# A change to a kernel

A Trainium2 kernel in raw Bass. Each change is traced through the code before it is run; then its result is given, and at the end why.

## The inputs

From the reference program:

~~~python
D_MODEL = 1024
BATCH = 1
SEQ = 256
DEPTH = 1
GLA_HEADS = 4
GLA_DK = D_MODEL // 16
GLA_DV = D_MODEL // 8
GLA_LOWRANK = 16
GLA_TAU = 16.0
GLA_CHUNK = 64
MOBA_HEADS = 4
MOBA_DH = 128
MOBA_BLOCK = 256
MOBA_TOPK = 3
MOBA_QCHUNK = 32
NUM_BUCKETS = 32
MAX_DISTANCE = 128
MAX_EXACT = NUM_BUCKETS // 2
D_FF = 2816
FFN_RES = 0.5
EPS = 1e-6
N_MOD = 9
GLA_QK_W = GLA_HEADS * GLA_DK
GLA_V_W = GLA_HEADS * GLA_DV
MOBA_W = MOBA_HEADS * MOBA_DH
IN_SIZES = (GLA_QK_W, GLA_QK_W, GLA_V_W, GLA_LOWRANK, GLA_V_W, MOBA_W, MOBA_W, MOBA_W, D_MODEL, D_MODEL)
IN_WIDTH = sum(IN_SIZES)
DEPTH_2 = 2
HEAD_DIM = 64
CONV_CH = 256
CONV_WIDTH = 3
HGRN_HEADS = 4
HGRN_DK = 64
HGRN_DV = 64
HGRN_QK = HGRN_HEADS * HGRN_DK
HGRN_WIDTH = HGRN_HEADS * HGRN_DV
CHUNK = 64
FOX_HEADS = 8
FOX_WIDTH = FOX_HEADS * HEAD_DIM
Q_BLOCK = 128
MIX_WIDTH = CONV_CH + HGRN_WIDTH + FOX_WIDTH
MIX_IN = sum(MIX_IN_SIZES)
MASK_VALUE = -1e30
_drawn_inputs = setup_inputs
def setup_inputs(seed=0):
    out = dict(first_inputs(seed))
    for name, value in second_inputs(seed + 1).items():
        if name != "x":
            out[name + "_2"] = value
    return out
def setup_inputs(seed=0):
    import zlib
    import numpy as np
    out = dict(_drawn_inputs(seed))
    spreads = {}
    factors = {'b_ada': 4.005,
     'norm_ff1': 4.383,
     'norm_mix': 2.799,
     'b_gla_lr': 5.848,
     'gla_norm': 6.442,
     'norm_ff2': 4.536,
     'ffn1_norm_2': 3.597,
     'hgrn_out_gain_2': 8.0,
     'fox_q_gain_2': 8.0,
     'fox_k_gain_2': 8.0,
     'ffn2_norm_2': 5.39}
    for name, (base, spread) in spreads.items():
        noise = np.random.default_rng([zlib.crc32(name.encode()), seed]).standard_normal(out[name].shape)
        drawn = base * np.exp(spread * noise) if base else spread * noise
        out[name] = __import__('jax').numpy.asarray(drawn.astype(out[name].dtype))
    for name, factor in factors.items():
        out[name] = (out[name] * factor).astype(out[name].dtype)
    return out
~~~

## The kernel

This version passes the check below. Parts that the changes do not touch are left out, as marked.

~~~python
from contextlib import ExitStack
import concourse.bass as bass
from concourse import mybir
import numpy as np
F32 = mybir.dt.float32
F32R = mybir.dt.float32r
U8 = mybir.dt.uint8
ALU = mybir.AluOpType
ACT = mybir.ActivationFunctionType
AX_X = mybir.AxisListType.X
P = 128
T = 256
TT = T // P
D = 1024
# ... lines 15 to 24 left out
PIECE = D
# ... lines 26 to 31 left out
TAU = 16.0
GLA_CHUNKS = [("lq", 0, "f"), ("lk", 256, "f"), ("lv0", 512, "t"), ("lv1", 768, "t"),
              ("aq0", 1552, "f"), ("aq1", 1808, "f"), ("ak0", 2064, "f"), ("ak1", 2320, "f"),
              ("av0", 2576, "t"), ("av1", 2832, "t"), ("g0", 1040, "f"), ("g2", 1296, "f")] + \
             [(f"g{4 + 2 * i}", 3088 + 256 * i, "f") for i in range(8)]
MIX_CHUNKS = [("g8", 1024, "f"), ("lq", 768, "f"), ("aq0", 1792, "f"), ("aq1", 2048, "f"),
              ("ak0", 2304, "f"), ("ak1", 2560, "f"), ("av0", 2816, "t"), ("g4", 0, "f"), ("av1", 3072, "t"),
              ("g6", 512, "f"), ("g12", 256, "f"), ("lv0", 1280, "t"), ("g0", 1536, "f")]
GLR_AT, GLR_N = 1024, 16
FF_AT, FF_N = 3328, 8
IN_CHUNKS = [GLA_CHUNKS, MIX_CHUNKS, MIX_CHUNKS]
ATT_HEADS = [4, 8, 8]
ATT_DH = [128, 64, 64]
# ... lines 45 to 50 stand in the diff
    def add(name, counts):
        first[name] = len(cols)
        cols.extend(counts)
    def ffn(i):
        add(f"up{i}", [SLOT] * KF)
        add(f"down{i}", [KF // 2 * P] * (2 * KD))
    ffn(0)
    add("in0", [SLOT] * len(GLA_CHUNKS))
    add("branch", [KD * P] * KD)
    add("out0", [SLOT] * 4)
    ffn(1)
    for layer in (1, 2):
        ffn(2 * layer)
        add(f"in{layer}", [SLOT] * len(MIX_CHUNKS))
        add(f"out{layer}", [SLOT] * 4)
# ... lines 66 to 92 left out
C_IDENT, C_ANTI, C_HEAD, C_CAUSAL = 0, 128, 256, 384
C_N = 512
def shape_constants():
    c = np.zeros((P, C_N), np.float32)
    i = np.arange(P)
    c[:, C_IDENT:C_IDENT + P] = np.eye(P)
# ... lines 99 to 118 left out
def build(nc, a, out):
    with ExitStack() as ctx:
        ctx.enter_context(nc.allow_non_contiguous_dma(reason="two vectors of a few elements"))
        def sb(name, shape, dt=F32):
            return ctx.enter_context(nc.sbuf_tensor(name, shape, dt))
        def sem(name):
            return ctx.enter_context(nc.semaphore(name))
        raw = sb("raw", [P, RING, SLOT])
        early = ExitStack()
        ada_first = early.enter_context(nc.sbuf_tensor("ada_first", [P, 2 * RING, SLOT], F32))
        early.close()
# ... lines 130 to 144 left out
        place_of_in_turn = ExitStack()
        mix_lo = place_of_in_turn.enter_context(nc.sbuf_tensor("mix_lo", [P, KD, T], F32R))
        place_of_in_turn.close()
        in_turn = sb("in_turn", [P, 2 * PIECE])
        ada_raw = in_turn[:].rearrange("p (a c) -> p a c", a=2)
        qz = in_turn[:].rearrange("p (a t) -> p a t", t=T)
        const = sb("const", [P, C_N])
        ones = sb("ones", [P, P])
        vec_a = sb("vec_a", [P, P])
        vec_b = sb("vec_b", [P, P])
        c_act = sb("c_act", [P, KD])
        mod = sb("mod", [P, ADA])
        gain = sb("gain", [P, 3, KD])
        half = sb("half", [P, 2 * KD])
        eps = sb("eps", [P, 1])
# ... lines 160 to 168 stand in the diff
        gain_f = sb("gain_f", [P, KD])
        wlr = sb("wlr", [P, KD, GLR_N])
        wlr_gain = sb("wlr_gain", [P, KD, GLR_N])
        ws = sb("ws", [P, 2, 2])
        wff = sb("wff", [P, 2, KD, FF_N])
# ... lines 174 to 180 stand in the diff
        lbt = sb("lbt", [P, 12])
        st_max = sb("st_max", [P, 2, 8])
        scratch = nc.dram_tensor("bias_by_distance", [4, 384], F32)
        intra = sb("intra", [P, 8, P])
        level_mask = sb("level_mask", [P, len(LEVELS) - 1, P], U8)
        toe = sb("toe", [P, 4, T])
        toe_row = toe[0:4, 0:2].rearrange("p a t -> p (a t)")[:, 0:384]
        sumsq_f, sq_f = toe[:, 0:2], toe[:, 2:4]
        rstd_f = toe[:, 1]
        qk_sq = toe
        second = ExitStack()
        ada_second = second.enter_context(nc.sbuf_tensor("ada_second", [P, KD, 2, D // 2], F32))
        second.close()
        def ada_half(half_, k):
            if half_:
                return ada_second[:, k]
            at = (2, 3, RING + 2, RING + 3)[k // 2]
            return ada_first[:, at, k % 2 * D:(k % 2 + 1) * D].rearrange("p (a c) -> p a c", a=2)
        hidden = ExitStack()
        hhi = hidden.enter_context(nc.sbuf_tensor("hhi", [P, KF, T], F32R))
        hlo = hidden.enter_context(nc.sbuf_tensor("hlo", [P, KF, T], F32R))
        hidden.close()
        lv = sb("lv", [P, TT, 512])
        place_of_aq_ak = ExitStack()
        mix_hi = place_of_aq_ak.enter_context(nc.sbuf_tensor("mix_hi", [P, KD, T], F32R))
        place_of_aq_ak.close()
        aq = sb("aq", [P, 4, T])
        ak = sb("ak", [P, 4, T])
        av = sb("av", [P, TT, 512])
        gat = sb("gat", [P, 20, T])
        lq, lk = gat[:, 16:18], gat[:, 18:20]
        mask_in = gat[:, 16:20].rearrange("p a t -> p (a t)")
        early_sum = [toe[:].rearrange("p (a b) t -> p a (b t)", a=2), intra[:].rearrange("p (a b) c -> p a (b c)", a=2)]
        piece_sums = [intra[:].rearrange("p a c -> p (a c)")] * 5 + [gat[:, 12:16].rearrange("p a t -> p (a t)")] * 2
# ... lines 215 to 217 left out
        cross = sb("cross", [P, 4, P])
        prob = sb("prob", [P, 384])
        prob_t = sb("prob_t", [P, 384])
        f_gate, f_log1p = [cross[0:8, 2 * i:2 * i + 2].rearrange("p a c -> p (a c)") for i in range(2)]
        negc = prob_t[0:8, 0:T]
        accs = ctx.enter_context(nc.psum_tensor("accs", [P, 1024], F32))
        psum = [ctx.enter_context(nc.psum_tensor(f"bank{i}", [P, 512], F32)) for i in range(2)]
        wide = ctx.enter_context(nc.psum_tensor("wide", [P, 1024], F32))
        ps_score = ctx.enter_context(nc.psum_tensor("ps_score", [P, 512], F32))
        ps_turn = ctx.enter_context(nc.psum_tensor("ps_turn", [P, 512], F32))
        acc = [accs[:, 0:512], accs[:, 512:1024]]
        ps_stat, ps_mod = psum
        def bank_pair(t):
            return (accs, wide)[t % 2][:].rearrange("p (a c) -> p a c", a=2)
        merged_hi = [hhi[:, (0, 2, 12, 14)[kk]:(0, 2, 12, 14)[kk] + 2] for kk in range(4)]
        merged_lo = [(hhi, hlo)[kk // 2][:, 16 + 2 * (kk % 2):18 + 2 * (kk % 2)] for kk in range(4)]
        ident = const[:, C_IDENT:C_IDENT + P]
# ... lines 235 to 242 stand in the diff
        chunk_used = sem("chunk_used")
        evacuated = sem("evacuated")
        silu_ready = sem("silu_ready")
        hid_ready = sem("hid_ready")
        hhi_ready = sem("hhi_ready")
        hlo_ready = sem("hlo_ready")
        ada_landed = [sem(f"ada_landed{i}") for i in range(2)]
        early_landed = [sem(f"early_landed{i}") for i in range(2 * KD)]
        early_mod = sem("early_mod")
        early_step = sem("early_step")
        masks_in, later, intra_clear = sem("masks_in"), sem("later"), sem("intra_clear")
        wff_ready = sem("wff_ready")
# ... lines 255 to 282 left out
        conv_ready, qz_clear = sem("conv_ready"), sem("qz_clear")
        lin_mixed = sem("lin_mixed")
        stat_f, rms_f, mean_f = sem("stat_f"), sem("rms_f"), sem("mean_f")
        normed = sem("normed")
        lk_ready = sem("lk_ready")
        l_ready = sem("l_ready")
        kexp_in, kexp_out = sem("kexp_in"), sem("kexp_out")
        diffs, decays = sem("diffs"), sem("decays")
        xqk_ready, level_ready, level_taken = sem("xqk_ready"), sem("level_ready"), sem("level_taken")
        lin_ready, lin_taken = sem("lin_ready"), sem("lin_taken")
        lin_sq, lin_stat, lin_rms = sem("lin_sq"), sem("lin_stat"), sem("lin_rms")
        gate_sig = sem("gate_sig")
        f_ready, f_taken, f_log, negc_ready = sem("f_ready"), sem("f_taken"), sem("f_log"), sem("negc_ready")
        scores_ready, max_ready, exp_ready = sem("scores_ready"), sem("max_ready"), sem("exp_ready")
        prob_ready, prob_turned, prob_t_ready = sem("prob_ready"), sem("prob_turned"), sem("prob_t_ready")
# ... lines 298 to 303 stand in the diff
        A_C, A_FF1, A_MIX, A_FF2, A_FIN, A_ADA = 0, 8, 16, 24, 32, 40
        A_GLAN, A_BGL, A_HG, A_FQ, A_FK = 112, 113, 115, 117, 119
        B_FF1, B_MIX, B_FF2, B_LB, B_CONV = 0, 16, 32, 48, 52
        A_ROWS, B_ROWS = 121, 64
        def rows(ap):
            return ap.rearrange("l (k c) -> (l k) c", c=P)
        small_loads = [
            (stage[A_C:A_C + 8, 0], rows(a["c"])), (stage[A_FF1:A_FF1 + 8, 0], rows(a["norm_ff1"])),
            (stage[A_MIX:A_MIX + 8, 0], rows(a["norm_mix"])), (stage[A_FF2:A_FF2 + 8, 0], rows(a["norm_ff2"])),
            (stage[A_FIN:A_FIN + 8, 0], a["norm_final"].rearrange("(k c) -> k c", c=P)),
            (stage[A_ADA:A_ADA + ADA, 0], rows(a["b_ada"])),
            (stage[A_GLAN:A_GLAN + 1, 0], a["gla_norm"]), (stage[A_BGL:A_BGL + 2, 0], rows(a["b_gla_lr"])),
        ]
        for at, name in ((A_HG, "hgrn_out_gain_2"), (A_FQ, "fox_q_gain_2"), (A_FK, "fox_k_gain_2")):
            small_loads += [(stage[at:at + 2, 0, 64 * i:64 * i + 64], a[name]) for i in range(2)]
# ... lines 319 to 342 left out
        def norm_gain(name):
# ... lines 344 to 346 left out
            at = {"up2": B_FF1, "in1": B_MIX, "up3": B_FF2, "up4": B_FF1 + 8, "in2": B_MIX + 8, "up5": B_FF2 + 8}[name]
            return vec_b[:, at:at + 8], zero8
# ... lines 349 to 394 left out
        block = ctx.enter_context(nc.Block())
        @block.sync
        def _(sp):
            def load(n, parts, it=0):
                sp.wait_ge(lo_ready, it * RING + n + 1)
                for dst, src in parts:
                    sp.dma_start(dst, src).then_inc(landed[n % RING], 16)
# ... lines 402 to 413 left out
            def ffn(i):
                n0 = FIRST[f"up{i}"]
                if i == 0:
                    load(n0 + 3, up_parts(i, n0 + 3, 3))
                with sp.Fori(1 if i == 0 else 0, KF // RING) as it:
                    for t in range(RING):
                        load(n0 + t, up_parts(i, n0 + t, t, it), it)
                for t in range(KF // RING * RING, KF):
                    load(n0 + t, up_parts(i, n0 + t, t))
                n0 = FIRST[f"down{i}"]
                with sp.Fori(0, 2 * KD // RING) as it:
                    for t in range(RING):
                        load(n0 + t, down_parts(i, n0 + t, t, it), it)
            def plain(w, n, at):
# ... lines 428 to 437 stand in the diff
                        v = kview(raw, (n0 + t) % RING, KD, P)
                        load(n0 + t, [(v[:, 4 * j:4 * j + 4],
                                       w[0, :, t * P:(t + 1) * P].rearrange("(k p) c -> p k c", p=P))
                                      for j, w in enumerate((a["w_br_gla"], a["w_br_moba"]))])
                n0 = FIRST[f"out{m}"]
                for t in range(4):
                    load(n0 + t, plain(out_w[m], n0 + t, 256 * t))
            for dst, src in small_loads[len(small_loads) // 2:]:
                sp.dma_start(dst, src).then_inc(small, 16)
            for half_ in range(2):
                for k in range(KD):
                    src = a["w_ada"][0, k * P:(k + 1) * P, 0:2 * D].rearrange("p (a c) -> p a c", a=2)
                    sp.dma_start(ada_half(half_, k), src[:, :, half_ * D // 2:(half_ + 1) * D // 2]
# ... lines 451 to 453 left out
            for dst, src in later_loads:
                sp.dma_start(dst, src).then_inc(later, 16)
# ... lines 456 to 463 left out
            for part, ks in enumerate(OUT_PARTS):
                c = slice(ks[0] * P, (ks[-1] + 1) * P)
                sp.wait_ge(out_taken, part + 1)
                sp.dma_start(out[0, :, c].rearrange("(a p) d -> p a d", p=P), staged[:, :, c]).then_inc(stored, 16)
            sp.wait_ge(stored, 16 * len(OUT_PARTS))
        @block.gpsimd
        def _(pool):
            link = Chain(pool, pool_done)
            def ada_load(j, it=0):
                if j >= 2:
                    pool.wait_ge(ada_step, it * RING + j - 1)
                k, at = j % KD, (2 + j // KD) * D
                src = a["w_ada"][0, k * P:(k + 1) * P, at:at + D] if isinstance(it, int) else \
                    a["w_ada"][0, k * P:(k + 1) * P, bass.ds(it * (RING * D // KD) + at, D)]
# ... lines 478 to 481 left out
            def level_diffs(m, l):
# ... lines 483 to 489 left out
                if s == P:
                    nc.gpsimd.tensor_copy(dr, br)
                    last = bl[:, :, s - 1:s].to_broadcast([P, 2, s])
                    ins = nc.gpsimd.tensor_tensor(dl, last, bl, ALU.subtract)
                else:
                    last = bl[:, :, s - 1:s].to_broadcast([P, 2 * T // (2 * s), s])
                    nc.gpsimd.tensor_tensor(dr, br, last, ALU.subtract)
                    ins = nc.gpsimd.tensor_tensor(dl, last, bl, ALU.subtract)
# ... lines 498 to 509 left out
            def conv(m):
                x_, c_, b_, y, tmp = gat[:, 4:6], gat[:, 6:8], gat[:, 12:14], u[:, 0:2], gat[:, 10:12]
                pool.wait_ge(evacuated, 2 + UNIT[f"in{m}"] + [name for name, _, _ in MIX_CHUNKS].index("g12") + 1)
                link(nc.gpsimd.tensor_tensor(x_, x_, c_, ALU.mult))
                def tap(w, hp):
                    at = B_CONV + 6 * (m - 1) + 2 * w + hp
                    return vec_b[:, at:at + 1]
                for hp in range(2):
                    link(nc.gpsimd.tensor_scalar(y[:, hp], x_[:, hp], tap(2, hp), 1.0, ALU.mult, ALU.mult))
                for w, back in ((1, 1), (0, 2)):
                    for hp in range(2):
                        link(nc.gpsimd.tensor_scalar(tmp[:, hp], x_[:, hp], tap(w, hp), 1.0, ALU.mult, ALU.mult))
                    link(nc.gpsimd.tensor_tensor(y[:, :, back:T], y[:, :, back:T], tmp[:, :, 0:T - back], ALU.add))
                nc.gpsimd.tensor_tensor(y, y, b_, ALU.mult).then_inc(conv_ready, 1)
# ... lines 524 to 530 stand in the diff
                        nc.gpsimd.memset(intra[:], 0.0).then_inc(intra_clear, 1)
                    l = s - LIN_FIRST[m]
                    if 1 <= l < len(LEVELS):
                        level_scale(m, l - 1)
                    if 0 <= l < len(LEVELS) - 1:
                        level_diffs(m, l)
                    if m == 0 and 1 <= s < 2 * KD - 1:
                        ada_load(5 * KD + 1 + s)
                if m:
                    conv(m)
            pool.dma_start(const[:], a["shape_constants"]).then_inc(consts, 16)
            pool.wait_ge(early_step, KD + 4)
            ada_load(0)
# ... lines 544 to 557 left out
        def _(act):
# ... lines 559 to 585 left out
            def square(name, m):
# ... lines 587 to 590 left out
                if name == "final":
                    nc.scalar.activation(sq_f[:, m % 2], h[:, m], ACT.Square,
                                         scale=vec_a[:, A_FIN + m:A_FIN + m + 1]).then_inc(squared_f, 1)
# ... lines 594 to 685 left out
            def mixer(m):
                n0, e0 = seg(f"in{m}")
                steps = STEPS[m]
                z, t_, l_ = gat[:, 8:10], gat[:, 4:6], gat[:, 6:8]
# ... lines 690 to 693 left out
                for s in range(steps):
# ... lines 695 to 698 left out
                    if s == (LIN_FIRST[m] - 1 if m else 1):
# ... lines 700 to 705 left out
                        if m:
                            link(nc.scalar.activation(gat[:, 12:14], z, ACT.Exp, scale=-1.0))
                            act.wait_ge(f_taken, m)
                            link(nc.scalar.activation(negc, f_gate, ACT.Abs))
                            link(nc.scalar.activation(negc, negc, ACT.Exp, scale=-1.0))
                        nc.scalar.activation(l_, t_, ACT.Ln, bias=1.0).then_inc(l_ready, 1)
                        if m:
                            for hp in range(2):
                                j = 2 * (m - 1) + hp
                                ins = nc.scalar.activation(gat[:, 14 + hp], gat[:, 12 + hp], ACT.Ln, bias=1.0,
                                                           scale=lb[:, j:j + 1])
                            ins.then_inc(l_ready, 1)
                            nc.scalar.activation(f_log1p, negc, ACT.Ln, bias=1.0).then_inc(f_log, 1)
# ... lines 719 to 721 left out
                    if m and s in (Q_AT + 1, K_AT + 1):
                        c = 2 * (m - 1) + (s == K_AT + 1)
                        for half_, ps in enumerate((ps_turn, ps_score)):
                            act.wait_ge(qk_summed, 2 * c + half_ + 1)
                            link(nc.scalar.activation(qk_sq[:, 2 * half_:2 * half_ + 2],
                                                      ps[:].rearrange("p (a t) -> p a t", a=2), ACT.Ln, bias=eps[:],
                                                      scale=1.0 / ATT_DH[m]))
                        nc.scalar.activation(qk_sq[:], qk_sq[:], ACT.Exp, scale=-0.5).then_inc(qk_root, 1)
# ... lines 730 to 753 left out
                    if m == 0 and s == LIN_OUT[m] + 2:
                        nc.scalar.activation(ds, gat[:, 0:w], ACT.Silu).then_inc(gate_sig, 1)
# ... lines 756 to 758 left out
                if m == 0:
                    act.wait_ge(evacuated, 2 + e0 + steps)
                    nc.scalar.activation(gat[:, 4:20], gat[:, 4:20], ACT.Sigmoid).then_inc(gate_sig, 1)
                else:
                    act.wait_ge(evacuated, 2 + e0 + steps)
                    nc.scalar.activation(ds, gat[:, 0:w], ACT.Silu).then_inc(gate_sig, 1)
# ... lines 765 to 786 left out
            nc.scalar.activation(c_act[:], vec_a[:, A_C:A_C + 8], ACT.Silu).then_inc(c_ready, 1)
            for k in range(KD):
                act.wait_ge(x_turned, k + 1)
                at = wide[:, k % 2 * 512:k % 2 * 512 + T]
                nc.scalar.copy(h[:, k], at)
                nc.scalar.activation(x_sq[k], at, ACT.Square).then_inc(x_taken, 1)
# ... lines 793 to 817 left out
        def _(dve):
            link = Chain(dve, dve_done)
            def split_lo(n, it=0):
                cols = COLS[n]
                dve.wait_ge(hi_ready, it * RING + n + 1)
                nc.vector.tensor_tensor(wlo[:, n % RING, 0:cols], raw[:, n % RING, 0:cols],
                                        whi[:, n % RING, 0:cols].bitcast(F32), ALU.subtract).then_inc(lo_ready, 1)
            def split_lo_half(n, side):
# ... lines 826 to 829 left out
                ins = nc.vector.tensor_tensor(wlo[:, n % RING, c], raw[:, n % RING, c], whi[:, n % RING, c].bitcast(F32),
                                              ALU.subtract)
# ... lines 832 to 836 left out
            def split_merged(kk):
                dve.wait_ge(uhi_ready, KD * SPLITS.index("out0") + 2 * kk + 2)
                nc.vector.tensor_tensor(merged_lo[kk], u[:, 2 * kk:2 * kk + 2], merged_hi[kk].bitcast(F32), ALU.subtract
                                        ).then_inc(ulo_ready, 2)
            def split_shift(name):
                shift = norm_gain(name)[1].unsqueeze(2)
                link(nc.vector.tensor_copy(uhi_shift[:, :, T:T + 1], shift))
                nc.vector.tensor_tensor(uhi_shift[:, :, T + 1:T + 2], shift, uhi_shift[:, :, T:T + 1].bitcast(F32),
                                        ALU.subtract).then_inc(shift_parts, 1)
            def gained_lo(q, g, k, it=0, per=0):
                dve.wait_ge(uhi_ready, it * per + KD * q + k + 1)
                nc.vector.scalar_tensor_tensor(out=tiles_of(ulo, k, it, per), in0=tiles_of(h, k, it, per),
                                               scalar=column(g, k, it, per),
                                               in1=tiles_of(uhi, k, it, per).bitcast(F32),
                                               op0=ALU.mult, op1=ALU.subtract).then_inc(ulo_ready, 1)
# ... lines 852 to 854 left out
            def norm(name, tiles=range(KD)):
                g, b = norm_gain(name)
                q = SPLITS.index("in0u" if name == "in0" else name)
                def low_part(k):
                    dve.wait_ge(uhi_ready, KD * q + k + 1)
                    nc.vector.scalar_tensor_tensor(out=ulo[:, k], in0=u[:, k], scalar=b[:, k:k + 1],
                                                   in1=uhi[:, k].bitcast(F32), op0=ALU.add, op1=ALU.subtract
# ... lines 862 to 875 left out
            def add_pair(name, count, p, it=0, signal=True):
# ... lines 877 to 880 left out
                ins = nc.vector.tensor_tensor(sums, sums, sq_pair, ALU.add)
                if name == "final":
                    dve.wait_ge(squared_f, it * 2 + count)
                    ins = nc.vector.tensor_tensor(sumsq_f, sumsq_f, sq_f, ALU.add)
# ... lines 885 to 888 left out
            def fold():
                return nc.vector.tensor_tensor(sumsq[:], sums[:, 0], sums[:, 1], ALU.add)
            def sums_done(name):
                if name == "final":
                    link(nc.vector.tensor_tensor(sumsq_f[:, 0], sumsq_f[:, 0], sumsq_f[:, 1], ALU.add))
                fold().then_inc(summed, 1)
            def by_token(n):
                return rstd[:, 0:T].unsqueeze(1).to_broadcast([P, n, T])
# ... lines 897 to 899 left out
            def final_norms():
                dve.wait_ge(stat_f, 1)
                link(nc.vector.tensor_scalar(sq_f[:, 0], ps_stat[:, 0:T], EPS, EPS * EPS * D, ALU.mult, ALU.add))
                nc.vector.tensor_tensor(sumsq_f[:, 0], ps_stat[:, T:2 * T], sq_f[:, 0], ALU.add).then_inc(mean_f, 1)
# ... lines 904 to 908 left out
            def early_sum_step(half_, k):
# ... lines 910 to 913 left out
                else:
                    dve.wait_ge(early_step, half_ * KD + k - first)
                    ins = nc.vector.scalar_tensor_tensor(out=dst, in0=ada_half(half_, k), scalar=c_act[:, k:k + 1],
                                                         in1=dst, op0=ALU.mult, op1=ALU.add)
                ins.then_inc(early_step, 1)
            def early_take(half_):
                def four(tile, at):
                    return tile[:, at:at + 2 * KD].rearrange("p (a k) -> p a k", a=2)[:, :, 4 * half_:4 * half_ + 4]
                g = gain[:, 0, 4 * half_:4 * half_ + 4]
                dve.wait_ge(early_mod, half_ + 1)
                link(nc.vector.tensor_tensor(four(mod, 0), four((ps_mod, ps_turn)[half_], 0), four(vec_a, A_ADA), ALU.add))
                link(nc.vector.tensor_scalar(g, four(mod, 0)[:, 1], 1.0, None, ALU.add))
                ins = nc.vector.tensor_tensor(g, g, vec_a[:, A_FF1 + 4 * half_:A_FF1 + 4 * half_ + 4], ALU.mult)
# ... lines 927 to 931 left out
            def ada_sum(j, it=0):
# ... lines 933 to 939 left out
                else:
                    dve.wait_ge(ada_step, it * RING + j)
                    ins = nc.vector.scalar_tensor_tensor(out=dst, in0=w, scalar=c_act[:, k:k + 1], in1=dst,
                                                         op0=ALU.mult, op1=ALU.add)
                ins.then_inc(ada_step, 1)
            def group_take(g, it=0):
                lo = (2 + g) * KD
                if isinstance(it, int):
                    dst, bias = mod[:, lo:lo + KD], vec_a[:, A_ADA + lo:A_ADA + lo + KD]
                else:
                    dst = mod[:, bass.ds(it * RING + lo, KD)]
                    bias = vec_a[:, bass.ds(it * RING + A_ADA + lo, KD)]
                dve.wait_ge(mod_ready, it + 2 * (g + 3))
                nc.vector.tensor_tensor(dst, ps_mod[:, 0:KD], bias, ALU.add).then_inc(mod_taken, 1)
            def gain_make(j, at):
                link(nc.vector.tensor_scalar(gain[:, j], mod[:, (3 * j + 1) * KD:(3 * j + 2) * KD], 1.0, None, ALU.add))
                nc.vector.tensor_tensor(gain[:, j], gain[:, j], vec_a[:, at:at + 8], ALU.mult).then_inc(mods, 1)
            def ffn(i, first_scale=None):
                n0, e0 = seg(f"up{i}")
                def step(t, it=0):
# ... lines 960 to 967 left out
                    else:
# ... lines 969 to 982 left out
                        if i == 1:
                            ins = nc.vector.scalar_tensor_tensor(out=pair[:, 1], in0=pair[:, 1], scalar=ws[:, t % 2, 1:2],
                                                                 in1=pair[:, 0], op0=ALU.add, op1=ALU.mult)
# ... lines 986 to 990 left out
                    nc.vector.tensor_tensor(tiles_of(hlo, t, it, RING), src, tiles_of(hhi, t, it, RING).bitcast(F32),
                                            ALU.subtract).then_inc(hlo_ready, 1)
# ... lines 993 to 1004 left out
                if i == 0:
                    dve.wait_ge(toe_psum, 1)
                    nc.vector.tensor_tensor(toe_row, ps_turn[0:4, 0:384], prob_t[0:4, :], ALU.add
                                            ).then_inc(toe_sb, 1)
                    dve.wait_ge(later, 16 * len(later_loads))
                    for l in range(2):
                        g = vec_b[:, B_MIX + 8 * l:B_MIX + 8 * l + 8].unsqueeze(2).to_broadcast([P, KD, FF_N])
# ... lines 1012 to 1020 left out
                def down(t, it=0):
# ... lines 1022 to 1025 left out
                    else:
# ... lines 1027 to 1035 left out
                        if i == 2:
                            nc.vector.scalar_tensor_tensor(out=hm, in0=hm, scalar=column(vec_a[:, A_FIN:A_FIN + 8], m, it, 2),
# ... lines 1038 to 1040 left out
                        nc.vector.scalar_tensor_tensor(out=hm, in0=acc[(e0 + m) % 2][:, 0:T], scalar=gm, in1=hm,
                                                       op0=ALU.mult, op1=ALU.add).then_inc(evacuated, 1)
# ... lines 1043 to 1059 left out
            def log_gates(m):
                z, l_, la, t_ = gat[:, 8:10], gat[:, 6:8], gat[:, 10:12], gat[:, 4:6]
                dve.wait_ge(l_ready, [1, 2, 4][m])
                link(nc.vector.scalar_tensor_tensor(out=la, in0=z, scalar=0.0, in1=l_, op0=ALU.min, op1=ALU.subtract))
                if m:
                    dve.wait_ge(l_ready, 2 * m + 1)
                    link(nc.vector.tensor_tensor(la, la, gat[:, 14:16], ALU.add))
                for hp in range(2):
                    for tt in range(TT):
                        v = la[:, hp, tt * P:(tt + 1) * P]
                        ins = nc.vector.tensor_tensor_scan(bcum[:, hp, tt * P:(tt + 1) * P], v, v, 0.0, ALU.add, ALU.bypass)
                ins.then_inc(bcum_ready, 1)
                if m:
                    nc.vector.scalar_tensor_tensor(out=t_, in0=z, scalar=0.0, in1=l_, op0=ALU.max, op1=ALU.add
                                                   ).then_inc(kexp_in, 1)
            def keys(m):
                dve.wait_ge(kexp_out, m)
                for hp in range(2):
                    j = 2 * (m - 1) + hp
                    nc.vector.tensor_scalar(lk[:, hp], lk[:, hp], lb[:, 4 + j:5 + j], None, ALU.mult
                                            ).then_inc(lk_ready, 1)
            def forget_gates(m):
# ... lines 1082 to 1092 stand in the diff
                    dve.wait_ge(intra_clear, 1)
                if l == 0:
                    ins = nc.vector.tensor_copy(cross[:], wide[:].rearrange("p (a b c) -> p a b c", b=2, c=P)[:, :, 0])
                elif LEVELS[l]:
                    s_ = LEVELS[l]
                    where = later_half(level_mask[:, l - 1], s_).unsqueeze(1).to_broadcast([P, 4, P // (2 * s_), s_])
                    for j in range(2):
                        into = intra[:, 4 * j:4 * j + 4].rearrange("p a (n b s) -> p a n b s", b=2, s=s_)[:, :, :, 1]
                        ins = nc.vector.copy_predicated(into, where, wide[:, 512 * j:512 * j + 256].rearrange(
                            "p (a n s) -> p a n s", a=4, s=s_))
                else:
                    ins = nc.vector.copy_predicated(intra[:], level_mask[:, l - 1].unsqueeze(1).to_broadcast([P, 8, P]),
                                                    wide[:].rearrange("p (a c) -> p a c", c=P))
# ... lines 1106 to 1120 left out
                c = sum(ATT_HEADS[:m]) + t
                dve.wait_ge(att_ready, c + 1)
                if m == 0:
                    ins = nc.vector.tensor_copy(u[:, 4 + t], ps_stat[:, T:2 * T])
                else:
                    q = slice(64 * (t % 2), 64 * (t % 2) + 64)
                    ins = nc.vector.tensor_copy(u[q, 4 + t // 2], ps_stat[q, T:2 * T])
                ins.then_inc(att_taken, 1)
            def qk_square(m, tile):
                nc.vector.tensor_tensor(qk_sq[:, 0:2], tile[:, 0:2], tile[:, 0:2], ALU.mult).then_inc(qk_squared, 1)
                nc.vector.tensor_tensor(qk_sq[:, 2:4], tile[:, 2:4], tile[:, 2:4], ALU.mult).then_inc(qk_squared, 1)
            def qk_norm(m, j):
# ... lines 1133 to 1140 stand in the diff
                for b in range(2):
                    r = slice(64 * b, 64 * b + 64)
# ... lines 1143 to 1148 stand in the diff
                ps = acc[(e0 + s) % 2][:].rearrange("p (a t) -> p a t", a=2)
                dve.wait_ge(chunk_used, RING + n0 + s + 1)
                v = nc.vector
                if name == "lq":
                    dst = lq
                elif name == "lk":
                    dst = lk
                elif name[:2] in ("lv", "av"):
                    c = 256 * int(name[2])
                    dst = (lv if name[0] == "l" else av)[:, :, c:c + 256]
                elif name[:2] in ("aq", "ak"):
                    c = 2 * int(name[2])
                    dst = (aq if name[1] == "q" else ak)[:, c:c + 2]
                else:
                    c = int(name[1:])
                    dst = gat[:, c:c + 2]
# ... lines 1165 to 1176 left out
                elif m == 0:
                    factor = {"aq": ATT_DH[0] ** -0.5}.get(name[:2], 1.0)
# ... lines 1179 to 1192 left out
            def lin_gate(m, lin, xs, ds):
                at = A_GLAN if m == 0 else A_HG + m - 1
                dve.wait_ge(lin_rms, m + 1)
                link(nc.vector.scalar_tensor_tensor(out=lin, in0=lin, scalar=vec_a[:, at:at + 1], in1=xs,
# ... lines 1197 to 1199 left out
            def split_mixed_lo(m, pairs):
                q = SPLITS.index("branch" if m == 0 else f"out{m}")
                for kk in pairs:
                    c = slice(2 * kk, 2 * kk + 2)
                    dve.wait_ge(uhi_ready, KD * q + 2 * PAIRS[m].index(kk) + 2)
                    nc.vector.tensor_tensor(mix_lo[:, c], u[:, c], mix_hi[:, c].bitcast(F32), ALU.subtract
                                            ).then_inc(ulo_ready, 2)
            def mixer(m):
# ... lines 1208 to 1212 left out
                for s in range(STEPS[m]):
                    if m and s == 0:
# ... lines 1215 to 1218 left out
                        link(nc.vector.tensor_tensor(f_gate, ps_score[0:8, 0:T], rstd[0:8, 0:T], ALU.mult))
                        nc.vector.tensor_scalar(f_gate, f_gate, fbias[:, m - 1:m], None, ALU.add
                                                ).then_inc(f_taken, 1)
                        continue
                    if m == 0 and s == 0:
# ... lines 1224 to 1229 left out
                        nc.vector.tensor_scalar(glr, glr, ws_glr, None, ALU.add).then_inc(dve_glr, 1)
                        norm("in0", range(4))
                        dve.wait_ge(pe_z, 1)
                        for hp in range(2):
                            ins = nc.vector.tensor_scalar(gat[:, 8 + hp], ps_score[:, hp * T:(hp + 1) * T],
                                                          vec_a[:, A_BGL + hp:A_BGL + hp + 1], None, ALU.add)
# ... lines 1236 to 1241 left out
                    if m and s in (Q_AT, K_AT):
                        dve.wait_ge(evacuated, 2 + e0 + s)
                        qk_square(m, aq if s == Q_AT else ak)
# ... lines 1245 to 1277 left out
                if m == 0:
                    n0, e0 = seg("branch")
                    dve.wait_ge(gate_sig, 2)
                    for t in range(KD):
# ... lines 1282 to 1286 left out
                        nc.vector.tensor_tensor(u[:, t], ps[:, 0:T], gat[:, 4 + t], ALU.mult)
                        ins = nc.vector.tensor_tensor(silu[:, t % 2], ps[:, T:2 * T], gat[:, 12 + t], ALU.mult)
                        ins.then_inc(evacuated, 1)
                        dve.wait_ge(evacuated, 2 + e0 + t + 1)
                        ins = nc.vector.tensor_tensor(u[:, t], u[:, t], silu[:, t % 2], ALU.add)
# ... lines 1292 to 1307 left out
                for t in range(4):
                    dve.wait_ge(chunk_used, RING + n0 + t + 1)
                    ps = acc[(e0 + t) % 2]
                    if m == 0:
                        for j in range(2):
                            g = mod[:, 5 * KD + 2 * t + j:5 * KD + 2 * t + j + 1]
                            ins = nc.vector.scalar_tensor_tensor(out=h[:, 2 * t + j], in0=ps[:, j * T:(j + 1) * T],
                                                                 scalar=g, in1=h[:, 2 * t + j],
                                                                 op0=ALU.mult, op1=ALU.add)
                    else:
                        ins = nc.vector.tensor_tensor(h[:, 2 * t:2 * t + 2], ps[:].rearrange("p (a t) -> p a t", a=2),
                                                      h[:, 2 * t:2 * t + 2], ALU.add)
                    ins.then_inc(evacuated, 1)
                    for k in (2 * t, 2 * t + 1):
                        gained_lo(SPLITS.index(FOLLOWS[f"out{m}"]), next_gain(f"out{m}"), k)
                    if t == 0 and m:
                        split_ahead(n0 + 1)
                    if t in (1, 2):
                        split_ahead(n0 + t + 1)
                    if t < 3:
                        add_pair(name, t + 1, t)
                add_pair(name, 4, 3, signal=False)
                sums_done(name)
            dve.sem_inc(lo_ready, RING)
            dve.sem_inc(evacuated, 2)
# ... lines 1333 to 1340 stand in the diff
            nc.vector.tensor_copy(vec_a[:, 0:A_ROWS], ps_score[:, 0:A_ROWS])
            ins = nc.vector.tensor_copy(vec_b[:, 0:B_ROWS], ps_score[:, P:P + B_ROWS])
            ins.then_inc(vec_ready, 1)
            dve.wait_ge(vec_ready, 1)
            link(nc.vector.tensor_scalar(vec_a[:, A_FQ:A_FQ + 2], vec_a[:, A_FQ:A_FQ + 2], ATT_DH[1] ** -0.5, None,
                                         ALU.mult))
            dve.wait_ge(c_ready, 1)
            for k in range(KD):
                early_sum_step(0, k)
            root("up0")
            for k in (DIRECT, DIRECT + 1):
                early_sum_step(1, k)
# ... lines 1353 to 1367 left out
            link(nc.vector.tensor_tensor(lbt[:, 0:2], l0, lbt[:, 8:10], ALU.subtract))
            nc.vector.tensor_tensor(lbt[:, 2:4], l1, lbt[:, 8:10], ALU.subtract).then_inc(lb_in, 1)
            dve.wait_ge(lb_exp, 1)
            link(nc.vector.tensor_tensor(lbt[:, 8:10], lbt[:, 4:6], lbt[:, 6:8], ALU.add))
# ... lines 1372 to 1374 left out
            link(nc.vector.tensor_tensor(lb[:, 0:2], lbt[:, 0:2], lbt[:, 0:2], ALU.subtract))
            link(nc.vector.tensor_tensor(lb[:, 2:4], lbt[:, 0:2], lbt[:, 2:4], ALU.add))
            link(nc.vector.tensor_tensor(lb[:, 2:4], lb[:, 2:4], lbt[:, 0:2], ALU.subtract))
            link(nc.vector.tensor_scalar(lb[:, 0:4], lb[:, 0:4], 0.0, 1.0, ALU.max, ALU.min))
            link(nc.vector.tensor_scalar(lb[:, 4:8], lb[:, 0:4], -1.0, 1.0, ALU.mult, ALU.add))
            link(nc.vector.tensor_tensor(gain_f[:], vec_a[:, A_FIN:A_FIN + 8], vec_b[:, B_FF1:B_FF1 + 8], ALU.mult))
# ... lines 1381 to 1388 left out
        def _(pe):
# ... lines 1390 to 1406 left out
            def first_tiles(n, dst, waits, parted=(KD - 2, None)):
                at, between = parted
                vh, vl = kview(whi, n % RING, KD, 256), kview(wlo, n % RING, KD, 256)
                for ks in (range(at), range(at, KD)):
# ... lines 1411 to 1478 left out
            def early_column(half_, j):
                at = j // 4 * KD + 4 * half_ + j % 4
                return (ps_mod, ps_turn)[half_][:, at:at + 1]
# ... lines 1482 to 1572 left out
            def level_column(hd, tt):
                return (4 * (hd % 2) + 2 * (hd // 2) + tt) * P
            def level_scores(m, l):
# ... lines 1576 to 1581 left out
                for hd in range(4):
                    r, hp = slice(64 * (hd % 2), 64 * (hd % 2) + 64), hd // 2
                    key = xqk[:, l % 2] if s else lk
                    query = xqk[:, l % 2] if s else lq
                    if l == 0:
                        j = level_column(hd, 0)
                        ins = mm(wide[:, j:j + P], key[r, hp, 0:P], query[r, hp, P:T], start=True, stop=True)
                    elif s:
                        for tt in range(TT):
                            c = slice(tt * P, (tt + 1) * P)
                            j = 512 * (hd % 2) + (2 * (hd // 2) + tt) * (P // 2)
                            ins = mm(wide[:, j:j + P // 2].rearrange("p (n s) -> p n s", s=s), key[r, hp, c],
                                     later_half(query[r, hp, c], s), start=True, stop=True)
                    else:
                        for tt in range(TT):
                            c = slice(tt * P, (tt + 1) * P)
                            j = level_column(hd, tt)
                            ins = mm(wide[:, j:j + P], key[r, hp, c], query[r, hp, c], start=True, stop=True)
                ins.then_inc(level_ready, 1)
            def lin_out(m):
                dv = LIN_DV[m]
                pe.wait_ge(level_taken, (m + 1) * len(LEVELS))
                for hd in range(4):
                    vals = [lv[:, tt, hd * dv:(hd + 1) * dv] for tt in range(TT)]
                    if m == 0:
                        dst = wide[:, hd * T:(hd + 1) * T]
                    else:
                        dst = wide[64 * (hd % 2):64 * (hd % 2) + 64, hd // 2 * T:(hd // 2 + 1) * T]
                    j = level_column(hd, 0) // P
# ... lines 1611 to 1614 left out
            def lin_norm(m):
                pe.wait_ge(lin_sq, m + 1)
                w = LIN_DV[m] * 4 // P
                xs = xqk[:].rearrange("p a b t -> p (a b t)")
                for j in range(w // 2):
                    ins = mm(wide[:, j * 512:(j + 1) * 512], ones[:] if m == 0 else same_head,
                             xs[:, j * 512:(j + 1) * 512], start=True, stop=True)
                ins.then_inc(lin_stat, 1)
            def att_scores(m, t):
                c = sum(ATT_HEADS[:m]) + t
                if c:
                    pe.wait_ge(exp_ready, 2 * c if t == 0 or m == 0 else 2 * c - 2)
# ... lines 1627 to 1645 stand in the diff
                c = sum(ATT_HEADS[:m]) + t
                pe.wait_ge(prob_ready, c + 1)
                if c:
                    pe.wait_ge(prob_t_ready, c)
                for j in range(3):
                    ins = nc.tensor.transpose(ps_turn[:, j * P:(j + 1) * P], prob[:, j * P:(j + 1) * P], ident)
                ins.then_inc(prob_turned, 1)
            def att_out(m, t):
                c = sum(ATT_HEADS[:m]) + t
                dh = ATT_DH[m]
                pe.wait_ge(prob_t_ready, c + 1)
                if c:
# ... lines 1658 to 1673 left out
            def qk_stat(m, j):
                c = 2 * (m - 1) + j
                for half_, ps in enumerate((ps_turn, ps_score)):
                    pe.wait_ge(qk_squared, 2 * c + half_ + 1)
                    mm(ps[:], same_head, qk_sq[:].rearrange("p k t -> p (k t)")[:, 512 * half_:512 * half_ + 512],
# ... lines 1679 to 1765 left out
            pe.sem_inc(chunk_used, RING)
            pe.wait_ge(consts, 16)
            pe.wait_ge(small, 16 * len(small_loads))
            nc.tensor.transpose(ps_score[:, 0:A_ROWS], stage[0:A_ROWS, 0], const[0:A_ROWS, C_IDENT:C_IDENT + A_ROWS])
            nc.tensor.transpose(ps_score[:, P:P + B_ROWS], stage[0:B_ROWS, 1],
                                const[0:B_ROWS, C_IDENT:C_IDENT + B_ROWS]).then_inc(turned_a, 1)
            pe.wait_ge(x_in, 16)
            xt = u[:].rearrange("p k t -> p (k t)")
            pe.sem_inc(mod_ready, 4)
            pe.wait_ge(set_up, 4)
            for k in range(KD + 2):
                if k >= 2:
                    pe.wait_ge(x_taken, k - 1)
                if k < KD:
                    for tt in range(TT):
                        at = k % 2 * 512 + tt * P
                        ins = nc.tensor.transpose(wide[:, at:at + P],
# ... lines 1783 to 1819 left out
~~~

## The check

Each version is built for the chip and then run in the instruction-level simulator with its race detector on. The run must end, and the outputs must be finite and agree with the reference within bounds. A version can fail by a data race, a semaphore race, a deadlock, NaN or inf, wrong values, a read of memory that it has not written, or a refusal by the build. The simulator fills memory that was never written with NaN and refuses most reads of bytes that still belong to an earlier tile.

## Change 1, to the kernel above

~~~diff
--- before.py
+++ after.py
@@ -45,6 +45,7 @@
 ATT_FIRST = [10, 7, 7]
 LIN_DV = [128, 64, 64]
 Q_AT, K_AT = 4, 6
+GATES_BEHIND = 10
 LIN_AT = [0, 2, 2]
 def chunk_columns():
     cols, first = [], {}
@@ -160,9 +161,6 @@
         zero8 = sb("zero8", [P, KD])
         half8 = sb("half8", [P, KD])
         sumsq = sb("sumsq", [P, T])
-        place_of_sq = ExitStack()
-        negc_parts = place_of_sq.enter_context(nc.sbuf_tensor("negc_parts", [P, T], F32R))
-        place_of_sq.close()
         sq = sb("sq", [P, T])
         stage = sq[:].rearrange("p (a c) -> p a c", a=2)
         rstd = sb("rstd", [P, T + TT])
@@ -174,7 +172,7 @@
         wgl = sb("wgl", [GLR_N, 256])
         rel = sb("rel", [NUM_BUCKETS, 4])
         fbias = sb("fbias", [8, 2])
-        pick_parts = sb("pick_parts", [P, 8], F32R)
+        unused = sb("unused", [P, 8])
         ident_r = sb("ident_r", [P, P], F32R)
         causal_r = sb("causal_r", [P, P], F32R)
         lb = sb("lb", [P, 8])
@@ -235,8 +233,12 @@
         anti = const[:, C_ANTI:C_ANTI + P]
         same_head = const[:, C_HEAD:C_HEAD + P]
         causal = const[:, C_CAUSAL:C_CAUSAL + P]
-        def pick(hd):
-            return pick_parts[:, hd:hd + 1].to_broadcast([P, P])
+        ak_even = [gat[:, 2:4], gat[:, 14:16]]
+        ak_odd = aq
+        def keyed(hd):
+            if hd % 2:
+                return qz[:, hd], ak_odd[:, hd // 2]
+            return qz[0:65, hd], ak_even[hd // 4][0:65, hd // 2 % 2]
         landed = [sem(f"landed{i}") for i in range(RING)]
         hi_ready = sem("hi_ready")
         lo_ready = sem("lo_ready")
@@ -298,6 +300,7 @@
         att_ready, att_taken = sem("att_ready"), sem("att_taken")
         toe_psum, toe_sb, toe_out, toe_in = sem("toe_psum"), sem("toe_sb"), sem("toe_out"), sem("toe_in")
         qk_squared, qk_summed, qk_root, qk_normed = sem("qk_squared"), sem("qk_summed"), sem("qk_root"), sem("qk_normed")
+        aq_free, gates_in = sem("aq_free"), sem("gates_in")
         lb_in, lb_exp = sem("lb_in"), sem("lb_exp")
         out_turned, out_taken, stored = sem("out_turned"), sem("out_taken"), sem("stored")
         dve_done, act_done, pool_done = sem("dve_done"), sem("act_done"), sem("pool_done")
@@ -428,10 +431,18 @@
                 v = kview(raw, n % RING, KD, 256)
                 src = w[:, at:at + 256].rearrange("(k p) c -> p k c", p=P)
                 return [(v[:, 4 * j:4 * j + 4], src[:, 4 * j:4 * j + 4]) for j in range(2)]
+            def gate_rows(m):
+                sp.wait_ge(negc_ready, m)
+                sp.wait_ge(aq_free, m)
+                for hd in range(8):
+                    row = ak_odd[0:1, hd // 2] if hd % 2 else ak_even[hd // 4][64:65, hd // 2 % 2]
+                    sp.dma_start(row, negc[hd:hd + 1]).then_inc(gates_in, 16)
             def mixer(m):
                 n0 = FIRST[f"in{m}"]
                 for s, (_, at, _) in enumerate(IN_CHUNKS[m]):
                     load(n0 + s, plain(in_w[m], n0 + s, at))
+                    if m and s == GATES_BEHIND:
+                        gate_rows(m)
                 if m == 0:
                     n0 = FIRST["branch"]
                     for t in range(KD):
@@ -524,7 +535,11 @@
             def mixer(m):
                 if m:
                     pool.wait_ge(evacuated, 2 + UNIT[f"up{2 * m}"] + 1)
-                    nc.gpsimd.memset(in_turn[:], 0.0).then_inc(qz_clear, 1)
+                    by_head = qz.rearrange("p (a b) t -> p a b t", b=2)
+                    link(nc.gpsimd.memset(in_turn[:], 0.0))
+                    link(nc.gpsimd.memset(by_head[64:65, :, 0], 1.0))
+                    link(nc.gpsimd.memset(by_head[0:1, :, 1], 1.0))
+                    pool.sem_inc(qz_clear, 1)
                 for s in range(STEPS[m]):
                     if m == 0 and s == 2:
                         pool.wait_ge(mod_ready, 2 * (4 + 3))
@@ -1082,11 +1097,8 @@
                 dve.wait_ge(f_log, m)
                 link(nc.vector.tensor_scalar(f_gate, f_gate, 0.0, None, ALU.min))
                 link(nc.vector.tensor_tensor(f_gate, f_log1p, f_gate, ALU.subtract))
-                nc.vector.tensor_scalar(negc_parts[:], const[:, 0:T], 0.0, None, ALU.mult)
-                link(nc.vector.tensor_tensor_scan(negc, f_gate, f_gate, 0.0, ALU.add, ALU.bypass))
-                link(nc.vector.tensor_copy(negc_parts[0:8], negc))
-                nc.vector.tensor_tensor(negc_parts[32:40], negc, negc_parts[0:8].bitcast(F32), ALU.subtract
-                                        ).then_inc(negc_ready, 1)
+                nc.vector.tensor_tensor_scan(negc, f_gate, f_gate, 0.0, ALU.add, ALU.bypass).then_inc(negc_ready, 1)
+                dve.wait_ge(negc_ready, m)
             def level_take(m, l):
                 dve.wait_ge(level_ready, m * len(LEVELS) + l + 1)
                 if m == 0 and l == 1:
@@ -1133,8 +1145,13 @@
                 dve.wait_ge(qk_root, 2 * (m - 1) + j + 1)
                 at = (A_FQ if j == 0 else A_FK) + m - 1
                 if j:
-                    nc.vector.scalar_tensor_tensor(out=ak[:], in0=ak[:], scalar=vec_a[:, at:at + 1], in1=qk_sq[:],
-                                                   op0=ALU.mult, op1=ALU.mult).then_inc(qk_normed, 1)
+                    for i in range(2):
+                        nc.vector.scalar_tensor_tensor(out=ak_even[i][0:64], in0=ak[0:64, 2 * i:2 * i + 2],
+                                                       scalar=vec_a[0:64, at:at + 1], in1=qk_sq[0:64, 2 * i:2 * i + 2],
+                                                       op0=ALU.mult, op1=ALU.mult)
+                        nc.vector.scalar_tensor_tensor(out=ak_odd[64:128, 2 * i:2 * i + 2], in0=ak[64:128, 2 * i:2 * i + 2],
+                                                       scalar=vec_a[64:128, at:at + 1], in1=qk_sq[64:128, 2 * i:2 * i + 2],
+                                                       op0=ALU.mult, op1=ALU.mult).then_inc(qk_normed, 1)
                     return
                 dve.wait_ge(qz_clear, m)
                 by_head = qz.rearrange("p (a b) t -> p a b t", b=2)
@@ -1143,6 +1160,7 @@
                     ins = nc.vector.scalar_tensor_tensor(out=by_head[r, :, b], in0=aq[r], scalar=vec_a[r, at:at + 1],
                                                          in1=qk_sq[r], op0=ALU.mult, op1=ALU.mult)
                     link(ins)
+                dve.sem_inc(aq_free, 1)
             def take(m, s):
                 n0, e0 = seg(f"in{m}")
                 name, _, kind = IN_CHUNKS[m][s]
@@ -1333,8 +1351,6 @@
             for tile, value in ((ones, 1.0), (eps, EPS), (zero8, 0.0), (half8, 0.5)):
                 nc.vector.memset(tile[:], value).then_inc(set_up, 1)
             dve.wait_ge(consts, 16)
-            nc.vector.tensor_tensor(pick_parts[:], const[:, C_IDENT:C_IDENT + 8], const[:, C_IDENT + 32:C_IDENT + 40],
-                                    ALU.add)
             nc.vector.tensor_copy(ident_r[:], ident)
             nc.vector.tensor_copy(causal_r[:], causal).then_inc(set_up, 1)
             dve.wait_ge(turned_a, 1)
@@ -1627,19 +1643,19 @@
                 if m == 0:
                     q, k = aq[:, t], ak[:, t]
                 else:
-                    q, k = qz[:, t], ak[:, t // 2]
+                    q, k = keyed(t)
                 ps = score_bank(m, t)
                 if m == 0 and t == 0:
                     pe.wait_ge(toe_in, 16)
                 if m and t == 0:
-                    pe.wait_ge(qk_normed, m)
-                    pe.wait_ge(negc_ready, m)
+                    pe.wait_ge(gates_in, 8 * 16 * m)
+                if m and t % 4 == 0:
+                    pe.wait_ge(qk_normed, 2 * (m - 1) + t // 4 + 1)
                 for dst, qs, n in ((ps[:, 0:P], slice(0, P), P), (ps[:, P:3 * P], slice(P, T), T)):
                     mm(dst, q[:, qs], k[:, 0:n], start=True, stop=False)
                     if m == 0:
                         ins = mm(dst, anti, toe[:, t, T - n:T], start=False, stop=True)
                     else:
-                        mm(dst, pick(t), negc_parts[:, 0:n], start=False, stop=False)
                         ins = mm(dst[:, n - P:n], ident_r[:], causal_r[:], start=False, stop=True)
                 ins.then_inc(scores_ready, 1)
             def att_turn(m, t):
~~~

### Trace

1. Hunks in order.
- `GATES_BEHIND = 10`, a load index.
- `negc_parts` (on the place of `sq`) is gone.
- `pick_parts` becomes `unused`, also [P, 8].
- `pick` gives way to `ak_even` (gat 2:4 and 14:16), `ak_odd = aq` and `keyed`.
- New semaphores `aq_free`, `gates_in`.
- SP gains `gate_rows`: eight row DMAs after load 10.
- Pool writes ones into `qz` row 64 (even heads) and row 0 (odd heads).
- `forget_gates` ends at the scan.
- `qk_norm` j=1 writes keys to `ak_even` and `ak_odd`, two increments; j=0 increments `aq_free`.
- The `pick_parts` setup is removed.
- `att_scores` uses `keyed`, new waits, and drops the pick matmul.

2. Space and addresses. `negc_parts` only shared the place of `sq`, and `unused` has the 32 bytes per partition of `pick_parts`. Every later address stays put, so the aliases (`hhi` over `lv`, `aq`, `ak`, `av`, `gat`; `mix_hi` over `aq`, `ak`; `mix_lo` over `in_turn`) keep their positions.

3. Is the algebra the same? Previously pick(hd) added negc[hd, key] to each score. For even head 2, q is qz[0:65, 2] and k is gat[0:65, 3]: rows 0..63 give the dot product, row 64 gives 1 times negc[2]. For odd head 3, q is qz[:, 3], k is aq[:, 1]: rows 64..127 hold queries and keys, row 0 is 1 times negc[3], and rows 1..63 are zeros times old aq values, which `take` wrote and which are finite. Head 6 maps to ak_even[1] index 1, gat 15, from ak[0:64, 3]; head 7 maps to aq 3. The sum is the same, with fp32 operands in place of a two-part split.

4. Are the ones intact? `link(nc.gpsimd.memset(in_turn[:], 0.0))` is followed by two linked row memsets and then `pool.sem_inc(qz_clear, 1)`. The Trainium skill warns that a GpSimd instruction is not a barrier for the next; the links supply waits, on `Chain` as named, its body being left out. The query writes cover 0:64 of b=0 and 64:128 of b=1, so neither row is overwritten.

5. The removed setup. `ident_r` and `causal_r` remain, with the `set_up` increment on the second copy. The count is still four memsets plus one.

6. `negc` lifetime. The scan increments `negc_ready`; SP does `sp.wait_ge(negc_ready, m)` and its DMAs read `negc`, which is prob_t[0:8, 0:256]. Could a `prob_t` write overtake the DMA? Scores of t=0 wait for `gates_in` at 128*m, and the chain scores, exp, `prob_ready`, transpose, `prob_t` follows. For m=1 the eight DMAs give exactly 128, for m=2 256, so no partial set meets the wait; round two needs `negc_ready` 2. Closed.

7. DMA targets. Is aq row 0 still being read as raw queries? `dve.sem_inc(aq_free, 1)` stands after linked instructions, so the reads are complete. SP waits for it. DVE later writes aq[64:128] only, disjoint from row 0, and gat rows 0..63, disjoint from row 64.

8. gat 14:16 also holds the ACT logs read by `link(nc.vector.tensor_tensor(la, la, gat[:, 14:16], ALU.add))`. Does that read precede the new writes? `log_gates` also uses gat 4:6 and 6:8, which chunks g4 (s=7) and g6 (s=9) overwrite. The DMA needs `aq_free` from j=0, due after the ACT root at s=5 and before `qk_square` at s=6 reuses `qk_sq`. Nine levels down to 0 must fit within thirteen steps, which suggests LIN_FIRST of at most 4 and logs at 3 at the latest. LIN_FIRST itself is left out; the linked read then stands before `aq_free`. gat 2:4 has no mixer chunk for m>0; `ds` is computed from gat[:, 0:w] with w = 64*4//128 = 2. Conv uses 4:8, 10:14. No clash is printed.

9. PE counts. j=1 increments `qk_normed` twice per layer. Waits: m=1, t=0 → 1, t=4 → 2; m=2 → 3, 4. Heads 0..3 use `ak_even[0]` and aq 0:2, written with i=0; heads 4..7 use i=1. The increment sits on the odd instruction, with the even one just before it. The Trainium skill states that VectorE's queue is strict FIFO, and the even instruction drains before the next; the link-free pair has no data dependence. No other printed wait names `qk_normed`.

10. Operand legality. `scalar_tensor_tensor` inputs, pointer scalar and output all start at partition 0 or all at 64, so no cross-quadrant input pair arises. The one-partition memsets start at 64 and 0. The matmul with 65 contraction rows starts both operands at partition 0. SP moves SBUF to SBUF without a cast or PSUM. All legal.

11. Deadlock? SP blocks after load n0+10 until `negc_ready` and `aq_free`. Those need chunks 0 to about 5, all loaded. In return PE's first scores wait for `gates_in`, so SP must get past `sp.wait_ge(lo_ready, it * RING + n + 1)` for n0+10. RING appears to be 4 (the loads and `it + 2 * (g + 3)` fit it), so this needs chunk n0+6 split. PE already waited at that place for `qk_normed`, whose root ACT emits at s = K_AT + 1 = 7, so DVE is past step 6, whose `take` needs chunk 6 used and hence split. Load 10 can be issued; blocked loads 11 and 12 are not needed by the awaited instructions. No cycle appears.

12. New hazard: aq now lives through attention, and mix_hi[:, 0:4] is the same bytes as aq. Pair 0 (conv, `u[:, 0:2]`) covers aq 0:2, keys of heads 1 and 3; pair 1 covers aq 2:4, heads 5 and 7. Can a high-part write land before those scores? The writer and PAIRS are left out. Pair 0 depends on `conv_ready`, after chunk g12 (index 10); attention starts at step 7, so head 3's scores belong to step 10 if one head is taken per step. Pair 1 depends on the linear output gate, after `act.wait_ge(evacuated, 2 + e0 + steps)`. Both are late, and once the writer has seen a later head's scores, PE order covers the earlier reads. For heads 5 and 7 the closing order is unseen.

13. Next layer: `take` rewrites aq and ACT rewrites gat 14:16 long after all scores of the previous layer were consumed through exp. Closed.

14. Weighing. Algebra, counts, lifetimes and the SP wait all close. The riskiest new access is PE reading odd keys from aq while `mix_hi` shares the place; the dependence on `conv_ready` and on the final `evacuated` wait makes the overwrite late, though the exact line is left out. The forecast is a pass, with a race on that alias as the main alternative.

Verdict before the run: it passes the check (chance of passing: 70 in 100).

### Result

The version passed the check. It also gave the right result on a Trainium2 chip.

## Why change 1 passed

A near version failed with a data race:

~~~text
RaceCondition: Single-core race (core 0)
WRITE(cross) without proper synchronization with prior op READ(cross) which is DVE instruction #769, but this WRITE is only synchronized with DVE instructions through #768.
Prior Instruction I-5148 : DVE TensorScalarPtr wait:S[dve_done]>=55 out=[dt.float32@prob_t_set:[[384, 8], [1, 256]]] in=[dt.float32@cross_set:[[512, 8], [1, 256]], 0, dt.float32@cross_set:[[512, 8], [1, 256]]] op0=AluOpType.add reverse0=False op1=AluOpType.bypass reverse1=False apply_transpose=False is_tensor_scalar_addr=False is_scalar_tensor_tensor=True is_tensor_tensor_scan=True negate_second_output=False  update:S[negc_ready]++1
[cut]
~~~

From that version to this one:

~~~diff
--- before.py
+++ after.py
@@ -1099,4 +1099,5 @@
                 link(nc.vector.tensor_tensor(f_gate, f_log1p, f_gate, ALU.subtract))
                 nc.vector.tensor_tensor_scan(negc, f_gate, f_gate, 0.0, ALU.add, ALU.bypass).then_inc(negc_ready, 1)
+                dve.wait_ge(negc_ready, m)
             def level_take(m, l):
                 dve.wait_ge(level_ready, m * len(LEVELS) + l + 1)
~~~

The easiest place to break was the end of `forget_gates`. The scan reads `f_gate`, which lies in `cross`, and writes `negc`, which lies in `prob_t`. Its increment goes to `negc_ready`, not to the `dve_done` chain that `link` uses. A later DVE instruction, likely `nc.vector.tensor_copy(cross[:], wide[:]...)` in `level_take` at l == 0, overwrites `cross`.

Before the change the scan was linked, and a linked copy and a subtract followed it. Removing `negc_parts` removed those links, so the scan became the last instruction and nothing on DVE waited for it. The added `dve.wait_ge(negc_ready, m)` makes DVE wait for the scan before it goes on; the count m is right because the scan increments once per layer.

The near version lacks only that line. Its message names the scan (output `prob_t`, input `cross`, update `negc_ready`) as the unsynchronized read, and says that the write is synchronized with DVE only through #768, one short of the scan, #769. The message cuts off the writing instruction; if it is that DVE copy, the rule is that the checker does not accept program order on DVE as ordering this write after the earlier read, and a semaphore wait or an explicit drain must do so. The skill's measured same-engine hazard is a read after a write, not this write after a read.

The trace in hindsight. The forecast was right, but the trace missed the line that decided it. Step 6 considered only the `negc` output against the DMAs and never the scan's `cross` input; no step mentions `dve.wait_ge(negc_ready, m)`, though step 1 notes that the function "ends at the scan".

Step 11's "Those need chunks 0 to about 5" is an estimate that the printed lines do not contradict. At `Q_AT` = 4, `qk_square` waits for `2 + e0 + s`, so the squares need only the units before step 4, but ACT emits the root that `aq_free` needs at s = 5, and the place of `qk_norm` among the steps is left out. The conclusion stands.

Steps 8 (LIN_FIRST), 11 (RING "appears to be 4") and 12 (the writer of `mix_hi`) rested on left-out lines. The pass settles the doubt on aq against `mix_hi` for the checker.

To carry over. When a change removes linked instructions after a DVE instruction, check that a wait or an explicit drain still covers the new last one before later DVE instructions overwrite its inputs, not only its output.
